# A change to a kernel

A Trainium2 kernel in raw Bass. Each change is traced through the code before it is run; then its result is given, and at the end why.

## The inputs

From the reference program:

~~~python
D_MODEL = 1024
BATCH = 1
SEQ = 256
DEPTH = 4
N_MIXERS = 3
N_A_LAYERS = (DEPTH + 2) // 3
N_B_LAYERS = (DEPTH + 1) // 3
N_C_LAYERS = DEPTH // 3
RMS_EPS = 1e-6
CONV_W = 3
NA_HEAD_DIM = 64
NA_HEADS = D_MODEL // NA_HEAD_DIM
GRID_W = 64
NA_MAX_ROWS = 8
NA_COLS = 16
NA_QCOLS = 16
NA_SPAN = NA_QCOLS + NA_COLS
HYENA_ORDER = 2
HYENA_BANDS = 16
HYENA_EMB = 1 + 2 * HYENA_BANDS
HYENA_FILTER_HIDDEN = 64
HYENA_DECAY_TARGET = 1e-2
HYENA_FAST_DECAY = 0.3
HYENA_SLOW_DECAY = 1.5
FFN_HIDDEN = ((8 * D_MODEL + 3 * 256 - 1) // (3 * 256)) * 256
DEPTH_2 = 1
N_META = 16
CHUNK = 128
META_PAD = (-N_META) % CHUNK
RET_HEADS = 8
RET_DK = 64
RET_DV = 128
RET_QK_W = RET_HEADS * RET_DK
RET_V_W = RET_HEADS * RET_DV
MLA_HEADS = 8
MLA_Q_RANK = 384
MLA_KV_RANK = 256
MLA_NOPE = 64
MLA_ROPE = 32
MLA_DV = 64
MLA_QK = MLA_NOPE + MLA_ROPE
D_FF = ((-(-8 * D_MODEL // 3) + 255) // 256) * 256
ROPE_BASE = 10000.0
GN_EPS = 1e-5
D_IN = int(sum(SPLIT_SIZES))
def setup_inputs(seed=0):
    out = dict(first_inputs(seed))
    for name, value in second_inputs(seed + 1).items():
        if name != "x":
            out[name + "_2"] = value
    return out
def setup_inputs(seed=0):
    import zlib
    import numpy as np
    out = dict(_drawn_inputs(seed))
    spreads = {}
    factors = {'b_q_norm_g': 8.0,
     'b_k_norm_g': 8.0,
     'b_rpb': 8.0,
     'c_short_b': 7.004,
     'c_f_b1': 8.0,
     'c_f_b2': 8.0,
     'c_f_freq': 8.0,
     'norm_mix_w_2': 8.0,
     'ret_gn_w_2': 8.0,
     'mla_q_norm_w_2': 8.0,
     'mla_kv_norm_w_2': 8.0,
     'norm_ffn_w_2': 7.53}
    for name, (base, spread) in spreads.items():
        noise = np.random.default_rng([zlib.crc32(name.encode()), seed]).standard_normal(out[name].shape)
        drawn = base * np.exp(spread * noise) if base else spread * noise
        out[name] = __import__('jax').numpy.asarray(drawn.astype(out[name].dtype))
    for name, factor in factors.items():
        out[name] = (out[name] * factor).astype(out[name].dtype)
    return out
~~~

## The kernel

This version passes the check below. Parts that the changes do not touch are left out, as marked.

~~~python
import math
from contextlib import ExitStack
import numpy as np
import concourse.bass as bass
from concourse import mybir
F32 = mybir.dt.float32
F32R = mybir.dt.float32r
ALU = mybir.AluOpType
ACT = mybir.ActivationFunctionType
AXX = mybir.AxisListType.X
P = 128
D = 1024
C = D // P
SEQ, META = 256, 16
L = SEQ + META
FF = 2816
FC = FF // P
DEPTH = 4
K8, K11 = 8, FC // 2
RING = 4
SLOT = K11 * P
EPS = 1e-6
GN_EPS = 1e-5
KINDS = ("conv", "attention", "hyena", "conv")
NH, HD, GW = 16, 64, 64
RH, RDK, RDV = 8, 64, 128
MH, NOPE, ROPE, MDV = 8, 64, 32, 64
MQK = NOPE + ROPE
# ... lines 29 to 33 left out
def _vec_layout():
    at = 0
    for name, n in (("mix_g", DEPTH * C), ("ffn_g", DEPTH * C), ("a_conv", 2 * 3 * C), ("c_conv", 3 * 24),
# ... lines 37 to 40 left out
        at += n
    return at
NVEC = _vec_layout()
# ... lines 44 to 54 stand in the diff
        self.tiles, self.block0 = tiles, block0
def plan():
    out, p, t, b, at = {}, 0, 0, 0, {K8: 0, K11: 0}
    seq = []
    for layer in range(DEPTH):
# ... lines 60 to 65 left out
        p, t, at[k] = p + n, t + tiles, at[k] + n
# ... lines 67 to 71 left out
PH, ORDER, PANELS = plan()
RTAB = {"center": 0, "rot": P, "cos": 2 * P, "sin": 2 * P + L, "back": 2 * P + 2 * L,
        "ahead": 2 * P + 2 * L + 3 * SEQ}
NRTAB = 2 * P + 2 * L + 6 * SEQ
MTAB = {"rot": 0, "cos": P, "sin": P + L}
NMTAB = P + 2 * L
HC = 512
HJ = HC // P
YBASE = {"in0": 0, "in1": 8, "in2": 16, "in3": 24, "ret": 32, "mla": 40, "mrg": 44}
TAPS = {"in0": 0, "in2": 8, "in3": 32}
YR = {"in0": 0, "in3": C, "mrg": 2 * C}
# ... lines 83 to 89 left out
        self.eng, self.sem, self.n = eng, sem, 0
# ... lines 91 to 94 left out
def build(nc, a, out):
    ctx = ExitStack()
    def sem(name):
        return ctx.enter_context(nc.semaphore(name))
    def sb(name, shape, dt=F32):
        return ctx.enter_context(nc.sbuf_tensor(name, shape, dt))
    def overlay(scope, parts):
        got = {}
        with ExitStack() as stage:
            for name, shape, dt in parts:
                got[name] = stage.enter_context(nc.sbuf_tensor(f"{scope}_{name}", shape, dt))
        return got
# ... lines 107 to 112 left out
    xh = sb("xh", [P, C, L], F32R)
    xl = sb("xl", [P, C, L], F32R)
    vec = sb("vec", [P, NVEC])
    con = sb("con", [P, NCON])
    eps = sb("eps", [P, 2])
    sumsq = sb("sumsq", [P, L])
    square = sb("square", [P, L])
    root = sb("root", [P, L])
    rinv = sb("rinv", [P, L])
    mean_sq = sb("mean_sq", [P, L])
    newton = sb("newton", [P, L])
# ... lines 124 to 128 left out
    bank = [ctx.enter_context(nc.psum_tensor(f"bank{i}", [P, 512], F32)) for i in range(8)]
    start = overlay("start", [("conv", [P, 40 * 256], F32), ("filt_in", [EMB, SEQ + FHID], F32),
                              ("filt_w2", [FHID, FHID], F32), ("filt_x", [FHID, SEQ], F32)])
    filt_in, filt_w2, filt_x = start["filt_in"], start["filt_w2"], start["filt_x"]
# ... lines 133 to 145 stand in the diff
                            ("decay", [P, 2, HC], F32), ("w3", [FHID, 2, HC], F32), ("inv", [P, 2, HJ], F32)]) | hyx
    rt = overlay("ret", Y + [("t", [P, 24, L], F32), ("yc", [P, RH, SEQ], F32), ("var", [P, RH, SEQ], F32),
# ... lines 148 to 170 left out
    def v(name, m=0):
        return vec[:, bass.ds(VEC[name] + m, 1)]
    def k_(name, n, rows=P):
        return con[0:rows, CON[name]:CON[name] + n]
    ident, ones = k_("ident", P), k_("ones", P)
    A = slice(META, L)
# ... lines 177 to 182 left out
    loaded = [sem(f"panel_loaded{i}") for i in range(RING)]
    start_loaded = sem("start_loaded")
    filt_loaded = sem("filt_loaded")
    panel_hi, panel_lo, panel_used = sem("panel_hi"), sem("panel_lo"), sem("panel_used")
    bank_free = sem("proj_bank_free")
    x_hi, x_lo = sem("x_hi"), sem("x_lo")
    sumsq_done, norm_total, root_ready, rinv_ready = (sem("sumsq_done"), sem("norm_total"), sem("root_ready"),
                                                      sem("rinv_ready"))
    gate_silu, hid_ready, hid_hi, hid_lo = sem("gate_silu"), sem("hid_ready"), sem("hid_hi"), sem("hid_lo")
    y_ready, y_hi, y_lo = sem("y_ready"), sem("y_hi"), sem("y_lo")
    dve_chain, act_chain, pool_chain = sem("dve_chain"), sem("act_chain"), sem("pool_chain")
# ... lines 194 to 202 stand in the diff
                                       "yps", "y", "centred", "yc", "squared", "vps2", "var", "rr")}
    ms = {s: sem(f"mla_{s}") for s in ("loaded", "squared", "sums", "rr", "normed", "krot", "kr", "vps", "vt", "pt1",
                                       "qps", "qraw", "rot", "q", "kps", "k", "scores", "max", "exp", "p",
                                       "turned", "pt0", "pt", "out")}
    gate_on = sem("gate_on")
    first_squares = sem("first_squares")
# ... lines 209 to 214 stand in the diff
    def _(sp):
        sp.dma_start(x[:, :, A], a["xT"]).then_inc(start_loaded, 16)
        sp.dma_start(x[:, :, 0:META], a["metaT"]).then_inc(start_loaded, 16)
        sp.dma_start(vec[:], a["vec"]).then_inc(start_loaded, 16)
# ... lines 219 to 221 left out
        def panels(ph, first, n):
            src, width = (a["w8"], K8 * P) if ph.k == K8 else (a["w11"], K11 * P)
            def one(i, j):
                p = ph.p0 + first + j + 4 * i
                slot = (ph.p0 + first + j) % RING
                if ph.p0 + first >= RING:
                    sp.wait_ge(panel_lo, p - RING + 1)
                sp.dma_start(raw[:, slot, 0:width], src[ph.block0 + first + j + 4 * i]).then_inc(loaded[slot], 16)
            if n >= 8:
                with sp.Fori(0, n // 4) as i:
                    for j in range(4):
                        one(i, j)
                for j in range(n % 4):
                    one(n // 4, j)
            else:
                for j in range(n):
                    one(0, j)
        def filter_inputs(n):
            half, order = n // 2, n % 2
# ... lines 241 to 244 left out
        for name in ORDER:
            ph = PH[name]
# ... lines 247 to 257 stand in the diff
                sp.dma_start(hy["fdft"][:], a["fdft"]).then_inc(hs["tables"], 16)
                sp.dma_start(hy["idft"][:], a["idft"]).then_inc(hs["tables"], 16)
# ... lines 260 to 286 left out
        for m in range(C):
            sp.wait_ge(out_ready, m + 1)
            sp.dma_start(out[:, m, :], x[:, m, A]).then_inc(stored, 16)
# ... lines 290 to 296 stand in the diff
                groups = [(2 * j, range(4)), (2 * j + 1, range(4))]
            elif ph.k == K11:
                groups = [(j // 2, range(K11 * (j % 2), K11 * (j % 2) + K11))]
            else:
# ... lines 301 to 308 stand in the diff
                for k in ks:
                    if ready is not None and (j == 0 or (ph.k == K11 and j == 1)):
                        pe.wait_ge(ready[0], ready[1] + k + 1)
                    wc = slice(w * P, (w + 1) * P)
                    first = k == 0
                    last = k == (FC - 1 if ph.k == K11 else len(ks) - 1)
                    pe.matmul(ps, whi[:, slot, wc], hi[:, k, cols], start=first, stop=False)
                    pe.matmul(ps, whi[:, slot, wc], lo[:, k, cols], start=False, stop=False)
                    mm = pe.matmul(ps, wlo[:, slot, wc], hi[:, k, cols], start=False, stop=last)
                    w += 1
            mm.then_inc(panel_used, 1)
# ... lines 320 to 328 left out
        def product(name, hi, lo, cols, ready, norm=None):
# ... lines 330 to 347 left out
        def filter_layer(layer):
# ... lines 349 to 351 left out
            else:
# ... lines 353 to 430 stand in the diff
                if n == 1:
# ... lines 432 to 574 left out
        def latent():
# ... lines 576 to 656 left out
            pe.wait_ge(y_lo, YBASE["mla"] + 4)
        pe.wait_ge(start_loaded, 64)
        filter_layer(0)
        total(0, A)
# ... lines 661 to 668 stand in the diff
                product(f"in{layer}", xh, xl, A, (x_lo, C * norm), norm)
# ... lines 670 to 672 left out
            bufs = {"conv": cm, "attention": at, "hyena": hy}[kind]
# ... lines 674 to 692 left out
    def steps(eng, ph, first, n, step, chain=None, per=0, ahead=4):
# ... lines 694 to 716 left out
    def _(act):
        link = Chain(act, act_chain)
        def split_hi(ph, first, i, j, k):
            if k is None:
                return
            p = ph.p0 + first + j
            act.wait_ge(loaded[p % RING], 16 * (p // RING + 2) + 16 * i)
            act.wait_ge(panel_used, p + 1 + 4 * i)
            nc.scalar.copy(whi[:, p % RING, 0:k * P], raw[:, p % RING, 0:k * P]).then_inc(panel_hi, 1)
# ... lines 726 to 729 left out
        def only_split(ph, first=0, n=None):
# ... lines 731 to 736 left out
        def first_taps(ph, first, n):
            def step(i, j, k):
# ... lines 739 to 746 left out
                nc.scalar.activation(dst, src, ACT.Identity, bias=bias,
                                     scale=conv_tap(ph.name, m)).then_inc(first_tap, 1)
# ... lines 749 to 763 left out
        def y_high(ph, first, n, dst, cols, ready0):
            w = slice(0, cols.stop - cols.start)
            def step(i, j, k):
                split_hi(ph, first, i, j, k)
                act.wait_ge(y_ready, ready0 + j + 1 + 4 * i)
                nc.scalar.copy(dst[:, j + 4 * i, cols], hid[:, j % 2, w]).then_inc(y_hi, 1)
# ... lines 770 to 835 stand in the diff
                for part in range(2):
# ... lines 837 to 1001 left out
        norm = 0
        for layer, kind in enumerate(KINDS):
# ... lines 1004 to 1045 left out
    def _(pool):
        link = Chain(pool, pool_chain)
        pool.wait_ge(start_loaded, 64)
        def decay_products():
            for h in range(RH):
                pool.wait_ge(re["e"], h + 1)
                e1 = rt["e1"][:, h % 2].rearrange("p a b -> p (a b)")
                nc.gpsimd.tensor_tensor(e1, e1, rt["e2"][:].rearrange("p a b -> p (a b)"),
# ... lines 1054 to 1072 stand in the diff
                s, base = bank_free, PH["down4"].t0 + 4
# ... lines 1074 to 1085 left out
    def dve_steps(*args):
        steps(nc.vector, *args, ahead=3)
    @block.vector
    def _(dve):
        link = Chain(dve, dve_chain)
        V = nc.vector
        def split_lo(ph, first, i, j, k):
            if k is None:
                return
            p = ph.p0 + first + j + 3
            dve.wait_ge(panel_hi, p + 1 + 4 * i)
            V.tensor_tensor(wlo[:, p % RING, 0:k * P], raw[:, p % RING, 0:k * P],
                            whi[:, p % RING, 0:k * P].bitcast(F32), ALU.subtract).then_inc(panel_lo, 1)
# ... lines 1099 to 1128 left out
        def scaled(ph, first, n, dst, keep=None):
            def step(i, j, k):
                m = j + 4 * i
                t = ph.t0 + first + j
                dve.wait_ge(panel_used, ph.p0 + first + j + 1 + 4 * i)
                d = dst(j, m)
                cols = A if d.shape[-1] == SEQ else B
                V.tensor_tensor(d, bank[(ph.b0 + first + j) % 4][:, 0:d.shape[-1]], rinv[:, cols],
                                ALU.mult).then_inc(bank_free, 1)
                if keep is not None:
                    dve.wait_ge(bank_free, t + 5 + 4 * i)
                    keep(j, m)
                split_lo(ph, first, i, j, k)
            return step
# ... lines 1143 to 1167 left out
        def short_conv(layer):
# ... lines 1169 to 1188 left out
            ready0, y0 = YR[f"in{layer}"], YBASE[f"in{layer}"]
            def step(i, j, k):
# ... lines 1191 to 1197 left out
                split_lo(ph, 16, i, j, k)
                dve.wait_ge(y_hi, y0 + m + 1)
# ... lines 1200 to 1258 stand in the diff
            def conv_step(i, j, k):
# ... lines 1260 to 1410 left out
            V.tensor_tensor(ml["kr"][rope, :], ml["c"][rope, 5, :], cos[rope, :], ALU.mult)
            link(V.tensor_tensor(up[rope, 0, :], bank[6][rope, B], sin[rope, :], ALU.mult))
            V.tensor_tensor(ml["kr"][rope, :], ml["kr"][rope, :], up[rope, 0, :], ALU.add).then_inc(ms["kr"], 1)
# ... lines 1414 to 1425 left out
                        e = V.tensor_scalar(s, s, ml["rs"][0:tn, h % 3, r:r + 1], None, ALU.mult)
# ... lines 1427 to 1441 left out
                        e = V.tensor_reduce(ml["mx"][:, h % 3, r:r + 1], bank[3 + r][:, B], AXX, ALU.max)
                    link(e)
                    V.tensor_scalar(ml["mx"][:, h % 3, :], ml["mx"][:, h % 3, :], -MQK ** -0.5, None,
                                    ALU.mult).then_inc(ms["max"], 1)
# ... lines 1446 to 1456 left out
        def filter_argument(layer):
            dve.wait_ge(filt_ps, layer + 1)
            F_, S_ = slice(0, FHID), slice(0, SEQ)
# ... lines 1460 to 1468 left out
        norm = 0
        for layer, kind in enumerate(KINDS):
# ... lines 1471 to 1526 left out
def shape_constants():
    f = np.float32
    con = np.zeros((P, NCON), f)
# ... lines 1530 to 1539 stand in the diff
        cos, sin, rot = np.ones((P, L), f), np.zeros((P, L), f), np.zeros((P, P), f)
        for r in range(first, rows):
# ... lines 1542 to 1548 left out
    ret = np.zeros((P, NRTAB), f)
# ... lines 1550 to 1558 left out
    mla = np.zeros((P, NMTAB), f)
# ... lines 1560 to 1568 left out
    fdft = np.concatenate([fcos, fsin, last], 1).astype(f).reshape(2, P, -1).transpose(1, 0, 2)
# ... lines 1570 to 1572 left out
    idft = np.concatenate([icos, isin], 0).astype(f).reshape(4, P, SEQ).transpose(1, 0, 2)
    tt = np.linspace(0.0, 1.0, SEQ, dtype=f)
    bands = np.linspace(1e-4, 15, 16, dtype=f)
    ang = (f(2.0 * math.pi) * np.arange(SEQ, dtype=f)[:, None] / f(SEQ) * bands).astype(f)
    z = np.concatenate([tt[:, None], np.cos(ang), -np.sin(ang)], -1).astype(f)
# ... lines 1578 to 1584 stand in the diff
        k = m.shape[0] // P
        if starts is None:
# ... lines 1587 to 1589 left out
    w8, w11 = [], []
    def add(ts):
# ... lines 1592 to 1599 left out
    for layer in range(DEPTH):
# ... lines 1601 to 1606 stand in the diff
    wi = w["w_in_2"][0]
    add(tiles(wi, range(0, 3072, P)))
# ... lines 1609 to 1616 left out
    vec = np.concatenate([
        cols(w["norm_mix_g"]), cols(w["norm_ffn_g"]), cols(w["a_conv_w"]), cols(w["c_short_w"]),
        cols(w["c_short_b"]), cols(w["c_f_skip"]), cols(w["norm_mix_w_2"]), cols(w["norm_ffn_w_2"]),
# ... lines 1620 to 1633 stand in the diff
        "decays": np.stack([w["ret_decay_fwd_2"][0], w["ret_decay_bwd_2"][0]])[None],
        "uq": chunked(w["w_uq_2"][0]), "uk": chunked(w["w_uk_2"][0]), "uv": chunked(w["w_uv_2"][0]),
    }
def kernel(**inputs):
# ... lines 1638 to 1641 left out
    args = {n: nc.dram_tensor(f"in_{n}", t.shape, mybir.dt.from_np(t.dtype), kind="ExternalInput").ap()
# ... lines 1643 to 1647 left out
~~~

## The check

Each version is built for the chip and then run in the instruction-level simulator with its race detector on. The run must end, and the outputs must be finite and agree with the reference within bounds. A version can fail by a data race, a semaphore race, a deadlock, NaN or inf, wrong values, a read of memory that it has not written, or a refusal by the build. The simulator fills memory that was never written with NaN and refuses most reads of bytes that still belong to an earlier tile. The race detector takes semaphore waits and drains, with what follows from them, as order. Queue order serves between TensorE's matmuls and transposes, except in the row-tile case below; on another engine it does not order a compute instruction's write after an earlier compute instruction's read, whatever the distance. It also counts as data races, when nothing orders them, two engines on one PSUM bank and 32-partition quadrant, reads included; two matmuls from different row tiles of one tiling mode into one bank and quadrant; and two Pool instructions in which different Q7 cores both read or both write the same 16 partitions, the cores being counted from each operand's start partition. A wait on an engine's compute instruction covers its earlier compute instructions. Most reads of SBUF or PSUM bytes last written under another tensor's name are refused, padding included.

## Change 1, to the kernel above

~~~diff
--- before.py
+++ after.py
@@ -44,11 +44,16 @@
 CON = {}
 def _con_layout():
     at = 0
-    for name, n in (("ident", P), ("ones", P), ("pair_ones", P), ("colmask", GW)):
+    for name, n in (("ident", P), ("ones", P)):
         CON[name] = at
         at += n
     return at
 NCON = _con_layout()
+WINDOW = (0, 32, 96, 128)
+QB = 64
+GRID_ROWS = SEQ // GW
+ATAB = {"kind": 0, "pair": 8 * NH, "mask": 8 * NH + 4, "spread": 8 * NH + 4 + 2 * P}
+NATAB = 8 * NH + 4 + 2 * P + 8 * P
 class Phase:
     def __init__(self, name, panels, k, panel0, tile0, bank0, tiles, block0):
         self.name, self.n, self.k, self.p0, self.t0, self.b0 = name, panels, k, panel0, tile0, bank0
@@ -133,13 +138,12 @@
     ffn = overlay("ffn", [("hh", [P, FC, L], F32R), ("hl", [P, FC, L], F32R)])
     Y = [("yh", [P, C, L], F32R), ("yl", [P, C, L], F32R)]
     cm = overlay("conv", Y + [("c", [P, C, SEQ], F32), ("cv", [P, C, SEQ], F32), ("cu", [P, 2, SEQ + 2], F32)])
-    att_fixed = [("qkv", [P, 24, SEQ], F32), ("bias", [P, NH, 6, GW], F32), ("nw", [P, 2, 4, SEQ], F32),
-                 ("sq", [P, 2, SEQ], F32)]
-    at = overlay("att", Y + att_fixed + [("s", [P, 3, 2, SEQ], F32), ("pt", [P, 2, 2, SEQ], F32),
-                                         ("vt", [P, 2, 2, P], F32), ("mx", [P, 3, 2], F32), ("sm", [P, 3, 2], F32),
-                                         ("rs", [P, 3, 2], F32)])
-    an = overlay("att_norm", [("ms", [P, 16, SEQ], F32), ("gap", [P, 2 * C * L - 16 * SEQ], F32)] +
-                 att_fixed + [("rr", [P, 16, SEQ], F32)])
+    at = overlay("att", Y + [("qkv", [P, 24, SEQ], F32), ("sq", [P, 4, SEQ], F32), ("km", [NH, SEQ], F32),
+                             ("kt", [NH, SEQ], F32), ("kr", [NH, SEQ], F32), ("qm", [P, 2 * NH], F32),
+                             ("qt", [P, 2 * NH], F32), ("qr", [P, 2 * NH], F32), ("gain", [P, 1], F32),
+                             ("bias", [P, 8, 4, P], F32), ("tab", [P, NATAB], F32), ("s", [P, 3, 4, P], F32),
+                             ("pt", [P, 2, 4, P], F32), ("vt", [P, 8, 4, P], F32), ("mx", [P, 3, 4], F32),
+                             ("sm", [P, 3, 4], F32), ("rs", [P, 3, 4], F32)])
     hy = overlay("hy", Y + [("z", [P, 24, SEQ], F32), ("rawz", [P, 2, SEQ + 2], F32),
                             ("H", [P, 2, 5, HC], F32), ("frY", [P, 4, HC], F32), ("t1", [P, HC], F32),
                             ("fdft", [P, 2, 2 * SEQ + P], F32), ("idft", [P, 4, SEQ], F32),
@@ -194,9 +198,8 @@
     eps_set = sem("eps_set")
     filt_ps, filt_arg, filt_sin = sem("filt_ps"), sem("filt_arg"), sem("filt_sin")
     bias_loaded, bias_masked = sem("bias_loaded"), sem("bias_masked")
-    na = {s: sem(f"na_{s}") for s in ("near_one", "squared", "sums", "ms", "rr", "rr2", "newton", "vps", "vt", "qk",
-                                      "scores",
-                                      "biased", "exp", "p", "turned", "pt", "out")}
+    na = {s: sem(f"na_{s}") for s in ("loaded", "squared", "sums", "k_root", "k_inv", "spread", "k_ready", "q_root",
+                                      "q_ready", "vps", "vt", "scores", "biased", "exp", "p", "turned", "pt", "out")}
     hs = {s: sem(f"hy_{s}") for s in ("tables", "filter_in", "F", "fr", "ab", "abs", "am", "norm", "inv", "Hps", "H",
                                       "turned", "ut", "U", "Y", "back", "z")}
     re = {s: sem(f"ret_{s}") for s in ("loaded", "lg", "silu", "rot", "roped", "vps", "vt", "e", "d", "scores", "sd",
@@ -209,6 +212,14 @@
     conv_in, first_tap = sem("conv_in"), sem("first_tap")
     out_ready, stored = sem("out_ready"), sem("stored")
     block = ctx.enter_context(nc.Block())
+    ATT_V = [(PH["in1"].b0 + 16) % 4, (PH["in1"].b0 + 17) % 4]
+    ATT_O = [(PH["in1"].b0 + 18) % 4, (PH["in1"].b0 + 19) % 4]
+    def unit_heads(u):
+        return [4 * (u // 2) + u % 2 + 2 * i for i in range(2)]
+    def by_column(ap):
+        return ap.rearrange("p (c r) -> p r c", r=GRID_ROWS)
+    def by_row(ap):
+        return ap.rearrange("p (r c) -> p r c", r=GRID_ROWS)
     def tiles_out(ph):
         return ph.t0 + ph.tiles + 4
     @block.sync
@@ -247,11 +258,11 @@
             if name == "in0":
                 panels(ph, 0, 4)
                 panels(ph, 4, 20)
-            elif name == "in1":
+            elif name == "up0":
                 panels(ph, 0, 8)
-                sp.wait_ge(panel_used, ph.p0)
+                sp.dma_start(at["tab"][:], a["att_tab"]).then_inc(na["loaded"], 16)
                 sp.dma_start(at["bias"][:], a["bias"]).then_inc(bias_loaded, 16)
-                panels(ph, 8, 16)
+                panels(ph, 8, ph.n - 8)
             elif name == "in2":
                 panels(ph, 0, 8)
                 sp.wait_ge(panel_used, ph.p0)
@@ -290,7 +301,7 @@
         sp.wait_ge(stored, 16 * C)
     @block.tensor
     def _(pe):
-        def panel(ph, i, j, hi, lo, cols, ready):
+        def panel(ph, i, j, hi, lo, cols, ready, place=None):
             slot = (ph.p0 + j) % RING
             pe.wait_ge(panel_lo, ph.p0 + j + 1 + 4 * i)
             if ph.name == "mla_out":
@@ -301,8 +312,10 @@
                 groups = [(j, range(K8))]
             w = 0
             for tile, ks in groups:
-                ps = bank[(ph.b0 + tile) % 4][:, 0:cols.stop - cols.start]
-                if ph.k == K11 and j % 2 == 0:
+                ps = bank[(ph.b0 + tile) % 4 if place is None else place[0]][:, 0:cols.stop - cols.start]
+                if place is not None:
+                    pe.wait_ge(bank_free, place[1])
+                elif ph.k == K11 and j % 2 == 0:
                     pe.wait_ge(bank_free, ph.t0 + tile + 3 + 2 * i)
                 elif ph.k == K8:
                     pe.wait_ge(bank_free, ph.t0 + tile + 1 + (8 if ph.name == "mla_out" else 4) * i)
@@ -353,78 +366,98 @@
                 pe.wait_ge(filt_sin, 1)
                 w, y = filt_w2[:], filt_hid[:]
             pe.matmul(bank[6][0:FHID, 0:SEQ], w, y, start=True, stop=True).then_inc(filt_ps, 1)
-        def attention_in(norm):
+        def attention(norm):
             ph = PH["in1"]
-            def head_sums(i, j, m):
+            def tab(name, at0, n, rows=P):
+                return at["tab"][0:rows, ATAB[name] + at0:ATAB[name] + at0 + n]
+            def head_sums(m):
                 pe.wait_ge(na["squared"], m + 1)
-                if j >= 2:
-                    pe.wait_ge(na["ms"], m - 1)
-                elif i is not None:
-                    pe.wait_ge(na["ms"], m - 1)
-                pe.matmul(bank[4 + j % 2][:, 0:SEQ], k_("pair_ones", P), at["sq"][:, j % 2, :], start=True,
-                          stop=True).then_inc(na["sums"], 1)
-            for j in range(4):
-                panel(ph, 0, j, xh, xl, A, (x_lo, C * norm))
-                if j == 0:
+                if m < 8:
+                    pe.matmul(bank[4][0:NH, 0:SEQ], tab("kind", NH * m, NH), at["sq"][:, m % 4, :], start=m == 0,
+                              stop=m == 7).then_inc(na["sums"], 1)
+                else:
+                    for r in range(2):
+                        mm = pe.matmul(bank[5][:, NH * r + 2 * (m - 8):NH * r + 2 * (m - 8) + 2],
+                                       at["sq"][:, m % 4, r * P:(r + 1) * P], tab("pair", 0, 2), start=True, stop=True)
+                    mm.then_inc(na["sums"], 1)
+            def spread(m):
+                if m == 0:
+                    pe.wait_ge(na["k_inv"], 1)
+                if m >= 4:
+                    pe.wait_ge(na["k_ready"], 2 * (m // 2) - 2)
+                pe.matmul(bank[6 + m // 2 % 2][:, SEQ * (m % 2):SEQ * (m % 2) + SEQ], tab("spread", P * m, P, NH),
+                          at["kr"][:], start=True, stop=True).then_inc(na["spread"], 1)
+            def turn_values(c):
+                pe.wait_ge(bank_free, ph.t0 + 16 + c + 5)
+                if c:
+                    pe.wait_ge(na["vt"], c)
+                else:
+                    pe.wait_ge(na["k_ready"], 8)
+                for b in range(4):
+                    mm = pe.transpose(bank[7][:, b * P:(b + 1) * P], at["qkv"][:, 16 + c, WINDOW[b]:WINDOW[b] + P],
+                                      ident)
+                mm.then_inc(na["vps"], 1)
+            def scores(u):
+                if u == 0:
+                    pe.wait_ge(na["k_ready"], 8)
+                    pe.wait_ge(na["q_ready"], 1)
+                if u >= 2:
+                    pe.wait_ge(na["biased"], u - 1)
+                rows = slice(HD * (u % 2), HD * (u % 2) + HD)
+                for i, n in enumerate(unit_heads(u)):
+                    for b in range(4):
+                        mm = pe.matmul(bank[4 + u % 2][QB * (b % 2):QB * (b % 2) + QB,
+                                                       (2 * i + b // 2) * P:(2 * i + b // 2 + 1) * P],
+                                       at["qkv"][rows, 8 + n // 2, QB * b:QB * b + QB],
+                                       at["qkv"][rows, n // 2, WINDOW[b]:WINDOW[b] + P], start=True, stop=True)
+                mm.then_inc(na["scores"], 1)
+            def turn_weights(u):
+                pe.wait_ge(na["p"], u + 1)
+                if u:
+                    pe.wait_ge(na["pt"], u)
+                else:
+                    pe.wait_ge(na["k_ready"], 8)
+                for i in range(4):
+                    mm = pe.transpose(bank[6][:, i * P:(i + 1) * P], at["s"][:, u % 3, i, :], ident)
+                mm.then_inc(na["turned"], 1)
+            def weigh_values(u):
+                g = u // 2
+                pe.wait_ge(na["pt"], u + 1)
+                pe.wait_ge(na["vt"], 2 * g + 2)
+                if u % 2 == 0 and g >= 2:
+                    pe.wait_ge(y_lo, YBASE["in1"] + 2 * g - 2)
+                rows = slice(HD * (u % 2), HD * (u % 2) + HD)
+                for i, n in enumerate(unit_heads(u)):
+                    for b in range(4):
+                        mm = pe.matmul(bank[ATT_O[g % 2]][rows, SEQ * i + QB * b:SEQ * i + QB * b + QB],
+                                       at["vt"][:, n // 2, b, rows],
+                                       at["pt"][:, u % 2, 2 * i + b // 2, QB * (b % 2):QB * (b % 2) + QB],
+                                       start=True, stop=True)
+                mm.then_inc(na["out"], 1)
+            for m in range(16):
+                panel(ph, 0, m, xh, xl, A, (x_lo, C * norm) if m == 0 else None)
+                if m == 0:
                     total(norm, A)
-                if j >= 2:
-                    head_sums(None, j - 2, j - 2)
-            with pe.Fori(1, 4) as i:
-                for j in range(4):
-                    panel(ph, i, j, xh, xl, A, None)
-                    head_sums(i, (j + 2) % 4, 4 * i + j - 2)
-            for j in range(4):
-                panel(ph, 4, j, xh, xl, A, None)
-                if j < 2:
-                    head_sums(4, j, 14 + j)
-            for j in range(4):
-                panel(ph, 5, j, xh, xl, A, None)
-        def attention():
-            for t in range(NH + 5):
-                if t == 2:
-                    pe.wait_ge(bank_free, tiles_out(PH["in1"]))
-                if t % 2 == 0 and 2 <= t < NH + 2:
-                    c = t // 2 - 1
-                    if c:
-                        pe.wait_ge(na["vt"], c)
-                    for r in range(2):
-                        mm = pe.transpose(bank[1][:, r * P:(r + 1) * P], at["qkv"][:, 16 + c, r * P:(r + 1) * P], ident)
-                    mm.then_inc(na["vps"], 1)
-                n = t
-                if n < NH:
-                    if n == 0:
-                        pe.wait_ge(na["qk"], 4)
-                    if n >= 2:
-                        pe.wait_ge(na["biased"], n - 1)
-                    rows = slice(HD * (n % 2), HD * (n % 2) + HD)
-                    for r in range(2):
-                        mm = pe.matmul(bank[4 + n % 2][:, r * SEQ:(r + 1) * SEQ],
-                                       at["qkv"][rows, n // 2, r * P:(r + 1) * P],
-                                       at["qkv"][rows, 8 + n // 2, :], start=True, stop=True)
-                    mm.then_inc(na["scores"], 1)
-                n = t - 2
-                if 0 <= n < NH:
-                    pe.wait_ge(na["p"], n + 1)
-                    if n >= 2:
-                        pe.wait_ge(na["pt"], n - 1)
-                    for kt in range(2):
-                        for r in range(2):
-                            mm = pe.transpose(bank[6 + n % 2][:, kt * SEQ + r * P:kt * SEQ + (r + 1) * P],
-                                              at["s"][:, n % 3, r, kt * P:(kt + 1) * P], ident)
-                    mm.then_inc(na["turned"], 1)
-                n = t - 4
-                if 0 <= n < NH:
-                    c = n // 2
-                    pe.wait_ge(na["pt"], n + 1)
-                    pe.wait_ge(na["vt"], c + 1)
-                    if c >= 2:
-                        pe.wait_ge(y_lo, YBASE["in1"] + c - 1)
-                    rows = slice(HD * (n % 2), HD * (n % 2) + HD)
-                    for kt in range(2):
-                        mm = pe.matmul(bank[2 + c % 2][rows, 0:SEQ], at["vt"][:, c % 2, kt, rows],
-                                       at["pt"][:, n % 2, kt, :], start=kt == 0, stop=kt == 1)
-                    mm.then_inc(na["out"], 1)
-            pe.wait_ge(y_lo, YBASE["in1"] + C)
+                    pe.wait_ge(na["loaded"], 16)
+                if m >= 2:
+                    head_sums(m - 2)
+                if m in (11, 13):
+                    for k in range(4):
+                        spread(2 * (m - 11) + k)
+            for t in range(12):
+                if t < 8:
+                    panel(ph, 0, 16 + t, xh, xl, A, None,
+                          (ATT_V[t % 2], ph.t0 + 16 + t + (1 if t < 2 else 3)))
+                if t == 0:
+                    head_sums(14)
+                    head_sums(15)
+                if 1 <= t <= 8:
+                    turn_values(t - 1)
+                    scores(t - 1)
+                if 3 <= t <= 10:
+                    turn_weights(t - 3)
+                if 4 <= t:
+                    weigh_values(t - 4)
         def hyena(norm):
             def filters(n):
                 pe.wait_ge(hs["filter_in"], 32 * (n + 1))
@@ -661,8 +694,7 @@
         norm = 0
         for layer, kind in enumerate(KINDS):
             if kind == "attention":
-                attention_in(norm)
-                attention()
+                attention(norm)
             elif kind == "hyena":
                 hyena(norm)
             else:
@@ -770,66 +802,44 @@
             steps(act, ph, first, n, step)
         def attention():
             ph = PH["in1"]
-            def squares(i, j, k):
-                m = j + 4 * i
-                split_hi(ph, 0, i, j, k)
-                act.wait_ge(bank_free, ph.t0 + j + 5 + 4 * i)
-                if not (isinstance(i, int) and m < 2):
-                    act.wait_ge(na["sums"], m - 1)
-                    nc.scalar.activation(an["ms"][:, m - 2, :], bank[4 + j % 2][:, 0:SEQ], ACT.Identity,
-                                         bias=eps[:, 0:1], scale=1.0 / HD).then_inc(na["ms"], 1)
-                nc.scalar.activation(at["sq"][:, j % 2, :], at["qkv"][:, m, :], ACT.Square).then_inc(na["squared"], 1)
-            for j in range(4):
-                squares(0, j, K8)
-            with act.Fori(1, 4) as i:
-                for j in range(4):
-                    squares(i, j, K8)
-            act.wait_ge(na["ms"], 12)
-            link(nc.scalar.activation(an["rr"][:, 0:12, :], an["ms"][:, 0:12, :], ACT.Ln))
-            for m in (14, 15):
-                act.wait_ge(na["sums"], m + 1)
-                nc.scalar.activation(an["ms"][:, m, :], bank[4 + m % 2][:, 0:SEQ], ACT.Identity,
-                                     bias=eps[:, 0:1], scale=1.0 / HD).then_inc(na["ms"], 1)
-            def split(j):
-                split_hi(ph, 16, 0, j, K8)
-            split(0)
-            act.wait_ge(na["ms"], 16)
-            link(nc.scalar.activation(an["rr"][:, 12:16, :], an["ms"][:, 12:16, :], ACT.Ln))
-            split(1)
-            for g in range(4):
-                rr = an["rr"][:, 4 * g:4 * g + 4, :]
-                nc.scalar.activation(rr, rr, ACT.Exp, scale=-0.5).then_inc(na["rr"], 1)
-                act.wait_ge(na["rr"], g + 1)
-                if g >= 2:
-                    act.wait_ge(na["newton"], g - 1)
-                nc.scalar.activation(an["nw"][:, g % 2], rr, ACT.Square).then_inc(na["rr2"], 1)
-                split(2 + g)
-            split(6)
-            split(7)
-            act.wait_ge(na["qk"], 4)
-            for t in range(NH + 4):
-                n = t - 3
-                if 0 <= n < NH:
-                    act.wait_ge(na["turned"], n + 1)
-                    if n >= 2:
-                        act.wait_ge(na["out"], n - 1)
-                    nc.scalar.copy(at["pt"][:, n % 2].rearrange("p a b -> p (a b)"),
-                                   bank[6 + n % 2][:]).then_inc(na["pt"], 1)
-                if t % 2 == 0 and 2 <= t < NH + 2:
-                    c = t // 2 - 1
+            def square(m):
+                act.wait_ge(bank_free, ph.t0 + m + 5)
+                if m >= 4:
+                    act.wait_ge(na["sums"], m - 3)
+                nc.scalar.activation(at["sq"][:, m % 4, :], at["qkv"][:, m, :], ACT.Square,
+                                     scale=HD ** -0.5).then_inc(na["squared"], 1)
+            for m in range(16):
+                split_hi(ph, 0, 0, m, K8)
+                square(m)
+                if m == 9:
+                    act.wait_ge(na["sums"], 8)
+                    nc.scalar.activation(at["kt"][:], bank[4][0:NH, 0:SEQ], ACT.Sqrt,
+                                         bias=eps[0:NH, 0:1]).then_inc(na["k_root"], 1)
+            for t in range(11):
+                if t == 1:
+                    act.wait_ge(na["sums"], 16)
+                    nc.scalar.activation(at["qt"][:], bank[5][:, 0:2 * NH], ACT.Sqrt,
+                                         bias=eps[:, 0:1]).then_inc(na["q_root"], 1)
+                if t < 8:
+                    split_hi(ph, 16, 0, t, K8)
+                c = t - 1
+                if 0 <= c < 8:
                     act.wait_ge(na["vps"], c + 1)
-                    if c >= 2:
-                        act.wait_ge(na["out"], 2 * c - 2)
-                    nc.scalar.copy(at["vt"][:, c % 2].rearrange("p a b -> p (a b)"),
-                                   bank[1][:, 0:2 * P]).then_inc(na["vt"], 1)
-                n = t
-                if 0 <= n < NH:
-                    act.wait_ge(na["biased"], n + 1)
-                    for r in range(2):
-                        e = nc.scalar.activation(at["s"][:, n % 3, r, :], at["s"][:, n % 3, r, :], ACT.Exp,
-                                                 bias=at["mx"][:, n % 3, r:r + 1],
-                                                 accum_out=at["sm"][:, n % 3, r:r + 1])
+                    nc.scalar.copy(at["vt"][:, c].rearrange("p a b -> p (a b)"), bank[7][:]).then_inc(na["vt"], 1)
+                u = t - 1
+                if 0 <= u < 8:
+                    act.wait_ge(na["biased"], u + 1)
+                    for i in range(4):
+                        e = nc.scalar.activation(at["s"][:, u % 3, i, :], at["s"][:, u % 3, i, :], ACT.Exp,
+                                                 bias=at["mx"][:, u % 3, i:i + 1], scale=-1.0,
+                                                 accum_out=at["sm"][:, u % 3, i:i + 1])
                     e.then_inc(na["exp"], 1)
+                u = t - 3
+                if 0 <= u < 8:
+                    act.wait_ge(na["turned"], u + 1)
+                    if u >= 2:
+                        act.wait_ge(na["out"], u - 1)
+                    nc.scalar.copy(at["pt"][:, u % 2].rearrange("p a b -> p (a b)"), bank[6][:]).then_inc(na["pt"], 1)
         def hyena():
             def magnitudes_of(n):
                 act.wait_ge(hs["ab"], n + 1)
@@ -1054,19 +1064,14 @@
                                         ALU.mult).then_inc(re["d"], 1)
         def mask_bias():
             pool.wait_ge(bias_loaded, 16)
-            bias = at["bias"][:].rearrange("p h j k -> p (h j) k")
-            mask = k_("colmask", GW).unsqueeze(1).broadcast_to([P, NH * 6, GW])
+            pool.wait_ge(na["loaded"], 16)
+            bias = at["bias"][:].rearrange("p u (i r) k -> p (u i) (r k)", i=2)
+            mask = at["tab"][:, ATAB["mask"]:ATAB["mask"] + 2 * P].unsqueeze(1).broadcast_to([P, NH, 2 * P])
             nc.gpsimd.tensor_tensor(bias, bias, mask, ALU.add).then_inc(bias_masked, 1)
-        def newton_products():
-            for g in range(4):
-                pool.wait_ge(na["rr2"], g + 1)
-                nw = an["nw"][:, g % 2]
-                nc.gpsimd.tensor_tensor(nw, nw, an["ms"][:, 4 * g:4 * g + 4, :], ALU.mult).then_inc(na["near_one"], 1)
         for norm in range(1, NORMS):
             cols = B if norm == 2 * DEPTH else A
-            if norm == 3:
+            if norm == 2:
                 mask_bias()
-                newton_products()
             if norm == 2 * DEPTH + 1:
                 decay_products()
             if norm == NORMS - 1:
@@ -1200,59 +1205,89 @@
                 V.tensor_tensor(cm["yl"][:, m, A], hid[:, j % 2, 0:SEQ], cm["yh"][:, m, A].bitcast(F32),
                                 ALU.subtract).then_inc(y_lo, 1)
             dve_steps(ph, 16, 8, step)
-        def y_from_bank(bufs, c, ps, cols, y0):
-            V.tensor_copy(bufs["yh"][:, c, cols], ps).then_inc(y_hi, 1)
+        def y_from_bank(bufs, c, ps, cols, y0, order=lambda ap: ap):
+            yh, yl = bufs["yh"][:, c, cols], bufs["yl"][:, c, cols]
+            if order is by_column:
+                ps, yh, yl = by_column(ps), by_row(yh), by_row(yl)
+            V.tensor_copy(yh, ps).then_inc(y_hi, 1)
             dve.wait_ge(y_hi, y0 + c + 1)
-            V.tensor_tensor(bufs["yl"][:, c, cols], ps, bufs["yh"][:, c, cols].bitcast(F32),
-                            ALU.subtract).then_inc(y_lo, 1)
+            V.tensor_tensor(yl, ps, yh.bitcast(F32), ALU.subtract).then_inc(y_lo, 1)
         def attention():
             ph = PH["in1"]
-            dve_steps(ph, 0, 16, scaled(ph, 0, 16, lambda j, m: at["qkv"][:, m, :]))
-            value = scaled(ph, 16, 8, lambda j, m: at["qkv"][:, 16 + m, :])
-            value(0, 0, K8)
-            value(0, 1, K8)
-            value(0, 2, K8)
-            for g in range(4):
-                value(0 if g == 0 else 1, (3 + g) % 4, K8)
-                dve.wait_ge(na["near_one"], g + 1)
-                rr = an["rr"][:, 4 * g:4 * g + 4, :]
-                nw = an["nw"][:, g % 2]
-                V.scalar_tensor_tensor(out=rr, in0=nw, scalar=-3.0, in1=rr, op0=ALU.add,
-                                       op1=ALU.mult).then_inc(na["newton"], 1)
-                dve.wait_ge(na["newton"], g + 1)
-                w = slice(4 * g, 4 * g + 4)
-                V.scalar_tensor_tensor(out=at["qkv"][:, w, :], in0=at["qkv"][:, w, :], scalar=v(("q_g", "k_g")[g // 2]),
-                                       in1=rr, op0=ALU.mult, op1=ALU.mult).then_inc(na["qk"], 1)
-            value(1, 3, K8)
-            dve.wait_ge(bias_masked, 1)
-            dve.wait_ge(na["qk"], 4)
-            for t in range(NH + 6):
-                n = t
-                if 0 <= n < NH:
-                    dve.wait_ge(na["scores"], n + 1)
-                    if n >= 3:
-                        dve.wait_ge(na["turned"], n - 2)
+            def evict(m, b):
+                dve.wait_ge(panel_used, ph.p0 + m + 1)
+                V.tensor_tensor(by_column(at["qkv"][:, m, :]), by_row(bank[b][:, 0:SEQ]), by_row(rinv[:, A]),
+                                ALU.mult).then_inc(bank_free, 1)
+            def key_inverse():
+                dve.wait_ge(na["k_root"], 1)
+                V.tensor_scalar(at["km"][:], bank[4][0:NH, 0:SEQ], EPS, None, ALU.add)
+                link(V.reciprocal(at["kr"][:], at["kt"][:]))
+                link(V.tensor_tensor(at["kt"][:], at["kr"][:], at["kr"][:], ALU.mult))
+                link(V.tensor_tensor(at["kt"][:], at["kt"][:], at["km"][:], ALU.mult))
+                link(V.tensor_scalar(at["kt"][:], at["kt"][:], -0.5, 1.5, ALU.mult, ALU.add))
+                V.tensor_tensor(at["kr"][:], at["kr"][:], at["kt"][:], ALU.mult).then_inc(na["k_inv"], 1)
+            def key_ready(m):
+                dve.wait_ge(na["spread"], 2 * (m // 2) + 2)
+                k = at["qkv"][:, m, :]
+                V.scalar_tensor_tensor(out=k, in0=k, scalar=at["gain"][:],
+                                       in1=bank[6 + m // 2 % 2][:, SEQ * (m % 2):SEQ * (m % 2) + SEQ], op0=ALU.mult,
+                                       op1=ALU.mult).then_inc(na["k_ready"], 1)
+            def query_inverse():
+                dve.wait_ge(na["q_root"], 1)
+                V.tensor_scalar(at["qm"][:], bank[5][:, 0:2 * NH], EPS, None, ALU.add)
+                link(V.reciprocal(at["qr"][:], at["qt"][:]))
+                link(V.tensor_tensor(at["qt"][:], at["qr"][:], at["qr"][:], ALU.mult))
+                link(V.tensor_tensor(at["qt"][:], at["qt"][:], at["qm"][:], ALU.mult))
+                link(V.tensor_scalar(at["qt"][:], at["qt"][:], -0.5, 1.5, ALU.mult, ALU.add))
+                V.scalar_tensor_tensor(out=at["qr"][:], in0=at["qr"][:], scalar=-HD ** -0.5, in1=at["qt"][:],
+                                       op0=ALU.mult, op1=ALU.mult).then_inc(na["q_ready"], 1)
+            def biased(u):
+                dve.wait_ge(na["scores"], u + 1)
+                if u == 0:
+                    dve.wait_ge(bias_masked, 1)
+                    dve.wait_ge(na["q_ready"], 1)
+                if u >= 3:
+                    dve.wait_ge(na["turned"], u - 2)
+                for i, n in enumerate(unit_heads(u)):
                     for r in range(2):
-                        b = at["bias"][:, n, 2 - 2 * r:6 - 2 * r, :].rearrange("p j k -> p (j k)")
-                        e = V.scalar_tensor_tensor(out=at["s"][:, n % 3, r, :],
-                                                   in0=bank[4 + n % 2][:, r * SEQ:(r + 1) * SEQ],
-                                                   scalar=0.25 * HD ** -0.5, in1=b, op0=ALU.mult, op1=ALU.add)
-                    link(e)
-                    link(V.tensor_reduce(at["mx"][:, n % 3, :], at["s"][:, n % 3], AXX, ALU.max))
-                    V.tensor_scalar(at["mx"][:, n % 3, :], at["mx"][:, n % 3, :], -1.0, None,
-                                    ALU.mult).then_inc(na["biased"], 1)
-                n = t - 1
-                if 0 <= n < NH:
-                    dve.wait_ge(na["exp"], n + 1)
-                    link(V.reciprocal(at["rs"][:, n % 3, :], at["sm"][:, n % 3, :]))
-                    for r in range(2):
-                        e = V.tensor_scalar(at["s"][:, n % 3, r, :], at["s"][:, n % 3, r, :],
-                                            at["rs"][:, n % 3, r:r + 1], None, ALU.mult)
-                    e.then_inc(na["p"], 1)
-                n = t - 5
-                if 0 <= n < NH and n % 2:
-                    dve.wait_ge(na["out"], n + 1)
-                    y_from_bank(at, n // 2, bank[2 + n // 2 % 2][:, 0:SEQ], A, YBASE["in1"])
+                        k = 2 * i + r
+                        e = V.scalar_tensor_tensor(out=at["s"][:, u % 3, k, :],
+                                                   in0=bank[4 + u % 2][:, k * P:(k + 1) * P],
+                                                   scalar=at["qr"][:, NH * r + n:NH * r + n + 1],
+                                                   in1=at["bias"][:, u, k, :], op0=ALU.mult, op1=ALU.subtract)
+                link(e)
+                V.tensor_reduce(at["mx"][:, u % 3, :], at["s"][:, u % 3], AXX, ALU.min).then_inc(na["biased"], 1)
+            def weights(u):
+                dve.wait_ge(na["exp"], u + 1)
+                link(V.reciprocal(at["rs"][:, u % 3, :], at["sm"][:, u % 3, :]))
+                s = at["s"][:, u % 3]
+                V.tensor_tensor(s, s, at["rs"][:, u % 3, :].unsqueeze(2).broadcast_to([P, 4, P]),
+                                ALU.mult).then_inc(na["p"], 1)
+            link(V.tensor_tensor(at["gain"][:], v("q_g"), v("k_g"), ALU.mult))
+            for m in range(16):
+                evict(m, (ph.b0 + m) % 4)
+                split_lo(ph, 0, 0, m, K8)
+                if m == 10:
+                    key_inverse()
+                if m >= 12:
+                    key_ready(2 * m - 24)
+                    key_ready(2 * m - 23)
+            for t in range(12):
+                if t < 8:
+                    evict(16 + t, ATT_V[t % 2])
+                    split_lo(ph, 16, 0, t, K8)
+                if t == 0:
+                    query_inverse()
+                if 1 <= t <= 8:
+                    biased(t - 1)
+                if 2 <= t <= 9:
+                    weights(t - 2)
+                if t >= 5 and t % 2:
+                    g = (t - 5) // 2
+                    dve.wait_ge(na["out"], 2 * g + 2)
+                    for i in range(2):
+                        y_from_bank(at, 2 * g + i, bank[ATT_O[g % 2]][:, SEQ * i:SEQ * i + SEQ], A, YBASE["in1"],
+                                    by_column)
         def hyena():
             ph = PH["in2"]
             link(V.memset(hy["rawz"][:], 0.0))
@@ -1530,10 +1565,18 @@
     con[:, CON["ident"]:CON["ident"] + P] = np.eye(P)
     con[:, CON["ones"]:CON["ones"] + P] = 1
     i = np.arange(P)
-    con[:, CON["pair_ones"]:CON["pair_ones"] + P] = i[:, None] // HD == i[None] // HD
-    qc, kc = i % GW, np.arange(GW)
-    c0 = np.clip(qc - 8, 0, GW - 16)[:, None]
-    con[:, CON["colmask"]:CON["colmask"] + GW] = np.where((kc >= c0) & (kc < c0 + 16), 0, -1e30)
+    i = np.arange(P)
+    att = np.zeros((P, NATAB), f)
+    for m in range(8):
+        att[i, ATAB["kind"] + NH * m + 2 * m + i // HD] = 1
+        att[2 * m + i // HD, ATAB["spread"] + P * m + i] = 1
+    att[i, ATAB["pair"] + i // HD] = 1
+    for r in range(2):
+        b = 2 * r + i // QB
+        qc = (QB * b + i % QB) // GRID_ROWS
+        kc = (np.array(WINDOW)[b][:, None] + np.arange(P)[None]) // GRID_ROWS
+        c0 = np.clip(qc - 8, 0, GW - 16)[:, None]
+        att[:, ATAB["mask"] + P * r:ATAB["mask"] + P * (r + 1)] = np.where((kc >= c0) & (kc < c0 + 16), 0, -1e30)
     def rope(rows, half, first):
         inv = (f(10000.0) ** (-np.arange(half, dtype=f) / f(half))).astype(f)
         ang = (np.arange(L, dtype=f)[:, None] * inv[None]).astype(f)
@@ -1578,7 +1621,7 @@
     lt = math.log(1e-2)
     deltas = np.abs(np.linspace(lt / 1.5, lt / 0.3, D, dtype=f))
     decay = np.exp(-tt[:, None] * deltas).astype(f).reshape(2, P, D).transpose(1, 0, 2)
-    return con, ret, mla, fdft, idft, z.T, decay
+    return con, att, ret, mla, fdft, idft, z.T, decay
 def lay_out(w):
     cols = lambda t: t.reshape(-1, P).T
     def tiles(m, starts=None):
@@ -1601,6 +1644,8 @@
         ts = tiles(mix_in[layer])
         if KINDS[layer] == "conv":
             ts = ts[8:24] + ts[0:8]
+        if KINDS[layer] == "attention":
+            ts = ts[8:16] + ts[0:8] + ts[16:24]
         add(ts)
         add(tiles(mix_out[layer]))
         add_ffn(w["f_w13"][layer][:, :FF], w["f_w13"][layer][:, FF:], w["f_w2"][layer])
@@ -1620,14 +1665,17 @@
         cols(w["norm_final_w_2"]), cols(w["ret_gn_w_2"]), cols(w["mla_q_norm_w_2"]), cols(w["mla_kv_norm_w_2"]),
         np.tile(w["b_q_norm_g"][0], 2)[:, None], np.tile(w["b_k_norm_g"][0], 2)[:, None],
         pad(w["c_f_b1"][0]), pad(w["c_f_b2"][0]), pad(w["c_f_freq"][0])], 1)
-    con, ret_tab, mla_tab, fdft, idft, zT, decay = shape_constants()
-    u, c = np.arange(P)[:, None, None] // GW, np.arange(P)[:, None, None] % GW
-    j, k = np.arange(6)[None, :, None], np.arange(GW)[None, None, :]
-    bias = w["b_rpb"][0][:, 5 - u + j, np.clip(k - c + 15, 0, 30)].transpose(1, 0, 2, 3)
+    con, att_tab, ret_tab, mla_tab, fdft, idft, zT, decay = shape_constants()
+    q = P * np.arange(2)[:, None] + np.arange(P)[None]
+    k = np.array(WINDOW)[q // QB][:, :, None] + np.arange(P)
+    rows = k % GRID_ROWS - (q % GRID_ROWS)[:, :, None] + 7
+    near = np.clip(k // GRID_ROWS - (q // GRID_ROWS)[:, :, None] + 15, 0, 30)
+    heads = [4 * (u // 2) + u % 2 + 2 * n for u in range(8) for n in range(2)]
+    bias = w["b_rpb"][0][heads][:, rows, near].reshape(8, 2, 2, P, P).transpose(3, 0, 1, 2, 4).reshape(P, 8, 4, P)
     chunked = lambda t: t.reshape(-1, P, t.shape[-1]).transpose(1, 0, 2)
     return {
         "xT": chunked(w["x"][0].T), "metaT": chunked(w["meta_tokens_2"].T), "vec": vec, "con": con,
-        "w8": np.stack(w8), "w11": np.stack(w11), "bias": bias,
+        "w8": np.stack(w8), "w11": np.stack(w11), "bias": bias, "att_tab": att_tab,
         "filt_in": np.concatenate([zT, w["c_f_w1"][0]], 1), "filt_w2": w["c_f_w2"][0],
         "filt_w3": w["c_f_w3"][0].reshape(FHID, 4, D), "fdft": fdft, "idft": idft, "decay": decay,
         "ret_tab": ret_tab, "mla_tab": mla_tab,
~~~

### Trace

1. Hunks in order:
 - `CON` drops `pair_ones` and `colmask`; `WINDOW`, `QB`, `GRID_ROWS` and `ATAB` are added.
 - The `att` overlay is rebuilt and `att_norm` removed; the `na` semaphores are renamed.
 - `ATT_V`, `ATT_O`, `unit_heads`, `by_column` and `by_row` are new.
 - SP loads `tab` and `bias` during `up0`.
 - `panel` gains `place`.
 - PE attention is rewritten over banks 4 to 7 plus `ATT_V` and `ATT_O`, with the trailing `y_lo` wait removed.
 - ACT attention is rewritten; Pool `mask_bias` moves to norm 2 and the Newton products go.
 - DVE `y_from_bank` and attention are rewritten.
 - Host tables, tile order and bias layout change.

2. Do the early loads overwrite live bytes? In `att`, Y takes 17408 bytes, `qkv` 24576, `sq` 4096, `km/kt/kr` 3072, `qm/qt/qr` 384, then `gain`: `bias` starts near 49540. The `ffn` overlay ends at 2·22·272·4 = 47872, `start` at 43520, `conv` at 35856. So `bias` and `tab` lie past all printed layer-0 overlays. `km` and `kt` do overlap `hl`, but are written only after in1 panels have run, hence after down0. The overlay ends near 98.4 KB against about 93.2 KB for the old `att_norm`; the full total cannot be formed from the printed lines, and growth is small.

3. Pool: `mask_bias` waits `bias_loaded` 16 and `na["loaded"]` 16, both issued by SP without any dependence on Pool's work from `mask_bias` on. The view is [P,16,256] and the mask, 256 columns at 132, broadcasts to it. DVE waits `bias_masked` before its first use. Closed.

4. Panels m = 0..15. PE panel m needs `panel_lo` from DVE step m−3, which needs `panel_hi` from ACT step m−4, which needs `panel_used` of panel m−4. No cycle. ACT `square(m)` reuses slot m%4 after `sums` ≥ m−3, that is unit m−4. `head_sums(m-2)` waits `squared` m−1. Keys come first because the host puts `ts[8:16]` first; `kind` maps tile m to rows 2m and 2m+1, and bank 4 accumulates with start at m=0 and stop at 7. No other group opens in bank 4 meanwhile.

5. Key inverse. ACT at m=9 waits `sums` 8, which PE gives after panel 9. DVE at m=10 waits `k_root`, so ACT and DVE reads of bank 4 are ordered. The unlinked `km` write precedes a linked reciprocal, and a wait covers earlier instructions. PE at m=11 waits `k_inv`, then spreads 0..3 into banks 6 and 7; DVE m=12 and 13 consume them. At PE m=13, spread 4 needs `k_ready` 2 (DVE m=12) and spread 6 needs `k_ready` 4. Does that last wait block itself? DVE m=13 needs panel 13, already issued, panel 16's high half from ACT step 12, and spreads 2 and 3, already issued. It completes.

6. WAR on keys: `key_ready` rewrites `qkv` tiles ACT squared. ACT's `k_root` instruction follows those squares, and spread follows `k_inv`. Ordered.

7. Queries: two matmuls per tile write bank 5 columns 16r+2(m−8), each a single start/stop group, so a cleared bit loses nothing: the Trainium skill's PSUM page says `first_mm` clears bits, not data. ACT waits `sums` 16, reached at PE t=0; DVE waits `q_root`; PE `scores(0)` waits `q_ready` before reusing banks 4 and 5.

8. Values: tile 16+t lands in `ATT_V[t%2]`. For t≥2 the wait is t0+16+t+3; the eviction of tile n brings `bank_free` to t0+n+5, so it proves tile 16+t−2 evicted. For t<2 it proves tile 12+t. `turn_values(c)` waits t0+c+21, tile 16+c evicted, and `vt` c for bank 7; c=0 waits `k_ready` 8, freeing banks 6 and 7 from DVE.

9. Scores and row tiles: unit u uses SBUF rows 64·(u%2) and bank 4+u%2. Units 0, 2, 4 keep row tile 0 in bank 4; odd ones keep row tile 64 in bank 5. Among the score units no bank mixes row tiles. Heads for u=3 are 5 and 7, tiles 2 and 3, matching `n // 2`. Reuse waits `biased` u−1. `weigh_values` contracts 128 rows, so both parities share the row tile.

10. Pipeline cycle test at t=4: PE `turn_weights(1)` waits `p` 2 (DVE t=3, needing exp 2 from ACT t=2) and `pt` 1 (ACT t=3, needing biased 3 from DVE t=3 and turned 1 from PE t=3). All are earlier. At t=5 DVE waits `out` 2, from PE t=5, whose `pt` 2 comes from ACT t=4. At t=8 PE waits `y_lo` base+2, from DVE t=5; at t=10 base+4, from DVE t=7. At t=11 `weigh_values(7)` waits `pt` 8 from ACT t=10. The last DVE trip, t=11, g=3, waits `out` 8. It ends.

11. Slots: `s` slot u%3 is rewritten after `turned` u−2; `rs` is rewritten after the same chain; `mx` after `exp`; `pt` slot u%2 after `out` u−1; `vt` has eight slots. `link(e)` precedes the reduction.

12. Does the removed wait expose out1? Its tile 0 uses the bank four-aligned with `ATT_V[0]`; PE has already waited for tiles 22 and 23 through `turn_values`. If out1's ready argument, in lines left out, is `y_lo`, panel 0 waits per k before any write to an `ATT_O` bank. PE order and that wait carry it.

13. Arithmetic: s is −(logit), min gives −max, and exp(−s+min) is the softmax numerator. One Newton step on each inverse root is correct, and `gain` holds both norms. Windows start at columns 0, 8, 24, 32: queries 16..31 need 8..38, window 8..39; queries 32..47 need 24..54; the last need 40..63. Bias transposes to (q,u,i,r,k), matching `at["bias"][:, u, k, :]` with k=2i+r. `y_from_bank` reverses the column order. Operands have one PSUM tensor input at most.

14. Remaining doubt is in unseen users of `pair_ones`, `total`'s bank and the space total; no printed line shows a fault. The riskiest new access is spread's reuse of bank 6, closed by `pe.wait_ge(na["k_ready"], 2 * (m // 2) - 2)`. The forecast is a pass.

Verdict before the run: it passes the check (chance of passing: 82 in 100).

### Result

The version passed the check. It also gave the right result on a Trainium2 chip.

## Why change 1 passed

A near version failed with a data race:

~~~text
PsumBankConflict: PSUM bank conflict (core 0): DVE READ(bank4) and the earlier Activation READ(bank4) both use PSUM bank 4, partitions 0-31, and nothing orders them: the earlier instruction is Activation instruction #183 and engine DVE is only synchronized with Activation instructions through #181.
Prior Instruction I-8286 : ACT Activation wait:S[na_sums]>=8 out=[dt.float32@att_kt_set:[[256, 16], [1, 256]]] in=[dt.float32@bank4_set:[[512, 16], [1, 256]], dt.float32@eps_set:[[2, 16], [1, 1]], 1, 0] func=ActivationFunctionType.Sqrt  update:S[na_k_root]++1
[cut]
~~~

From that version to this one:

~~~diff
--- before.py
+++ after.py
@@ -385,5 +385,5 @@
                     pe.wait_ge(na["k_inv"], 1)
                 if m >= 4:
-                    pe.wait_ge(na["k_ready"], m - 3)
+                    pe.wait_ge(na["k_ready"], 2 * (m // 2) - 2)
                 pe.matmul(bank[6 + m // 2 % 2][:, SEQ * (m % 2):SEQ * (m % 2) + SEQ], tab("spread", P * m, P, NH),
                           at["kr"][:], start=True, stop=True).then_inc(na["spread"], 1)
@@ -1220,7 +1220,6 @@
                                 ALU.mult).then_inc(bank_free, 1)
             def key_inverse():
-                dve.wait_ge(na["sums"], 8)
+                dve.wait_ge(na["k_root"], 1)
                 V.tensor_scalar(at["km"][:], bank[4][0:NH, 0:SEQ], EPS, None, ALU.add)
-                dve.wait_ge(na["k_root"], 1)
                 link(V.reciprocal(at["kr"][:], at["kt"][:]))
                 link(V.tensor_tensor(at["kt"][:], at["kr"][:], at["kr"][:], ALU.mult))
@@ -1229,5 +1228,5 @@
                 V.tensor_tensor(at["kr"][:], at["kr"][:], at["kt"][:], ALU.mult).then_inc(na["k_inv"], 1)
             def key_ready(m):
-                dve.wait_ge(na["spread"], m + 1)
+                dve.wait_ge(na["spread"], 2 * (m // 2) + 2)
                 k = at["qkv"][:, m, :]
                 V.scalar_tensor_tensor(out=k, in0=k, scalar=at["gain"][:],
@@ -1235,7 +1234,6 @@
                                        op1=ALU.mult).then_inc(na["k_ready"], 1)
             def query_inverse():
-                dve.wait_ge(na["sums"], 16)
+                dve.wait_ge(na["q_root"], 1)
                 V.tensor_scalar(at["qm"][:], bank[5][:, 0:2 * NH], EPS, None, ALU.add)
-                dve.wait_ge(na["q_root"], 1)
                 link(V.reciprocal(at["qr"][:], at["qt"][:]))
                 link(V.tensor_tensor(at["qt"][:], at["qr"][:], at["qr"][:], ALU.mult))
~~~

The easiest break is an unordered meeting of engines in banks 4 to 7. The message names Activation's `Sqrt` read of `bank4` (I-8286, updating `na_k_root`) and a DVE read of `bank4`. Both engines had waited only for `sums` 8. The near version computed `km` from `bank[4]` before `dve.wait_ge(na["k_root"], 1)`, so two reads could meet in partitions 0-31.

Here that wait stands first in `key_inverse`. `query_inverse` likewise waits `q_root` before its `bank[5]` read.

Two sibling lines keep TensorE and DVE apart in banks 6 and 7. `key_ready` waits `2 * (m // 2) + 2`, so both spreads of a bank are written before DVE reads either. `spread` waits `2 * (m // 2) - 2`: spread 4 waits for 2 where the near version waited for 1, and spread 6 for 4 where it waited for 3. The run stopped on bank 4; the other three pairs were not run to a failure.

The deciding rule comes from the message and from the Trainium skill's page on PSUM: two engines must not access one bank and 32-partition quadrant at once, reads included. That page reports error status and wrong data on a chip. The near version on a chip: not run.

The trace in hindsight. Step 5 decided it: DVE at m=10 waits `k_root`, so the two reads of bank 4 are ordered. Step 7 gives the same order for bank 5, and steps 5 and 14 cover the reuse of banks 6 and 7. Step 5 does not spell out that `key_ready` waits for both spreads of a bank.

Step 12 rests on the left-out ready argument of the next phase, and step 2 formed no space total. The pass settles that the build found space and that the doubts of step 14 about `pair_ones` and the bank used by `total` did no harm; the chip run gave right values.

To carry over. When two engines come to read one PSUM bank after the same producer, check that one waits on the other's completion, not only on the producer. When two tiles share a bank, check that the waits count both halves.
